# A change to a kernel

A Trainium2 kernel in raw Bass. Each change is traced through the code before it is run; then its result is given, and at the end why.

## The inputs

From the reference program:

~~~python
D_MODEL = 1024
BATCH = 1
SEQ = 1024
DEPTH = 1
CHUNK = 64
EPS = 1e-6
D_MIX = D_MODEL
CONV_K = 4
SSD_HEADS = 8
SSD_HEAD_DIM = 64
SSD_DIM = SSD_HEADS * SSD_HEAD_DIM
SSD_GROUPS = 2
SSD_STATE = 128
SSD_CONV_DIM = SSD_DIM + 2 * SSD_GROUPS * SSD_STATE
ATT_HEADS = 4
ATT_KV_HEADS = 2
ATT_HEAD_DIM = 64
ATT_DIM = ATT_HEADS * ATT_HEAD_DIM
ATT_KV_DIM = ATT_KV_HEADS * ATT_HEAD_DIM
WINDOW = 128
WIN_CHUNKS = WINDOW // CHUNK
GDN_HEADS = 4
GDN_HEAD_K = 64
GDN_HEAD_V = 64
GDN_KDIM = GDN_HEADS * GDN_HEAD_K
GDN_DIM = GDN_HEADS * GDN_HEAD_V
GDN_CONV_DIM = 2 * GDN_KDIM + GDN_DIM
FF = ((8 * D_MODEL // 3 + 255) // 256) * 256
IN_SIZES = (ATT_DIM, ATT_KV_DIM, ATT_KV_DIM,
            SSD_DIM, SSD_CONV_DIM, SSD_HEADS,
            GDN_CONV_DIM, GDN_DIM, GDN_HEADS, GDN_HEADS)
IN_COLS = sum(IN_SIZES)
GRID_W = 64
HEAD_DIM = 64
N_Q_HEADS = 8
N_KV_HEADS = 2
GQA_GROUP = N_Q_HEADS // N_KV_HEADS
ATTN_WIDTH = N_Q_HEADS * HEAD_DIM
Q_BLOCK = 128
CHUNK_2 = 128
def setup_inputs(seed=0):
    out = dict(first_inputs(seed))
    for name, value in second_inputs(seed + 1).items():
        if name != "x":
            out[name + "_2"] = value
    return out
def setup_inputs(seed=0):
    import zlib
    import numpy as np
    out = dict(_drawn_inputs(seed))
    spreads = {}
    factors = {'attn_sinks': 64.0,
     'ssd_conv_b': 5.304,
     'gdn_dt_bias': 33.688,
     'gdn_norm_w': 3.557,
     'norm_gain_2': 3.81,
     'q_gain_2': 8.0,
     'k_gain_2': 8.0,
     'ln_v_gain_2': 8.0,
     'ln_v_bias_2': 33.575,
     'b_spatial_2': 8.0,
     'b_merge_2': 8.0,
     'gdn_A_log': 8.0}
    for name, (base, spread) in spreads.items():
        noise = np.random.default_rng([zlib.crc32(name.encode()), seed]).standard_normal(out[name].shape)
        drawn = base * np.exp(spread * noise) if base else spread * noise
        out[name] = __import__('jax').numpy.asarray(drawn.astype(out[name].dtype))
    for name, factor in factors.items():
        out[name] = (out[name] * factor).astype(out[name].dtype)
    return out
~~~

## The kernel

This version passes the check below. Parts that the changes do not touch are left out, as marked.

~~~python
from contextlib import ExitStack
from itertools import islice
import numpy as np
import concourse.bass as bass
from concourse import mybir
F32 = mybir.dt.float32
F32R = mybir.dt.float32r
BF16 = mybir.dt.bfloat16
I32 = mybir.dt.int32
ALU = mybir.AluOpType
ACT = mybir.ActivationFunctionType
AX = mybir.AxisListType.X
P = 128
T = 1024
NT = T // P
# ... lines 16 to 25 left out
def consts_of_shapes():
# ... lines 27 to 38 left out
    c1 = np.concatenate([ident, upper, block, *levels, neg, *alibi], axis=1).astype(np.float32)
# ... lines 40 to 45 left out
    two = [np.tile(m, (1, 2)).reshape(NT, P, 2 * 64).transpose(1, 0, 2).reshape(P, NT * P) for m in (ct, st)]
    return np.ascontiguousarray(c1), np.ascontiguousarray(np.concatenate(two, 1).astype(np.float32))
# ... lines 48 to 89 left out
        add("w_in_2", 8, 0, [(O2_Q + 128 * j, 128)], [("q2", j)])
    add("w_in_2", 8, 0, [(O2_V, 128)], [("v2", 0)])
    add("w_in_2", 8, 0, [(O2_GA, 128)], [("ga", 0)])
    for o, kind in ((O2_VI, "vi"), (O2_GA, "ga"), (O2_U, "u2"), (O2_GB, "gb")):
        for j in range(kind == "ga", 4):
            add("w_in_2", 8, 0, [(o + 128 * j, 128)], [(kind, j)])
    for j in range(0, 8, 2):
        for s in range(2):
            add("w_in_2", 8, 0, [(O2_M + 128 * (j + s), 128)], [("sga", j + s)])
        for s in range(2):
            add("w_in_2", 8, 0, [(O2_M + 1024 + 128 * (j + s), 128)], [("sgb", j + s)])
        add("w_proj_attn_2", 4, 0, [(128 * j, 256)], [("ya", j), ("ya", j + 1)])
        add("w_proj_gmlp_2", 4, 0, [(128 * j, 256)], [("yb", j), ("yb", j + 1)])
    token_major("w_out_2", "wo2")
    return ws, units
NORMED = (3, 6, 7)
EXTRA = {("wo", (1, 2)): 4, ("wo", (1, 3)): 6}
MUL = (0, 3, 1, 2, 4, 6, 5)
ADD, SUB = ALU.add, ALU.subtract
DOWN = (
    ("M4", [(1, 1)], None, SUB, [(1, 0), (0, 0)], [(0, 0, None), (1, 0, None)]),
    ("M7", [(1, 0), (1, 1)], SUB, ADD, [(1, 0), (1, 1)], [(0, 0, ADD)]),
    ("M1", [(0, 0), (1, 1)], ADD, ADD, [(0, 0), (1, 1)], [(0, 0, ADD), (1, 1, None)]),
    ("M5", [(0, 0), (1, 0)], ADD, None, [(1, 1)], [(0, 1, None), (0, 0, SUB)]),
    ("M3", [(0, 0)], None, SUB, [(0, 1), (1, 1)], [(0, 1, ADD), (1, 1, ADD)]),
    ("M2", [(0, 1), (1, 1)], ADD, None, [(0, 0)], [(1, 0, ADD), (1, 1, SUB)]),
    ("M6", [(0, 1), (0, 0)], SUB, ADD, [(0, 0), (0, 1)], [(1, 1, ADD)]),
)
SIDE = (0, 2, 4, 6)
CLOSING = (6,)
PAIRS = tuple(range(9)) + (10, 9)
ND = len(PAIRS)
LAST = {(0, 0): 3, (0, 1): 4, (1, 0): 5, (1, 1): 6}
def f_home(p, m, t):
    if p == 0:
        return 156 + 4 * m + 2 * t, None
    if p == 10:
        return 108 + 4 * m + 2 * t, None
    if m == 1 and p < 9:
        return (172 if t else 188) + 2 * (p - 1), None
    if p < 3:
        return 164 + 4 * (p - 1) + 2 * t, None
    n = {(1, 1): 0, (0, 0): p - 2, (0, 1): p + 5, (1, 0): 15}[m, t]
    return (32 * (n // 4 % 2) + 16 + 4 * (n % 4) + 2 if n < 8 else 32 * (n // 4 % 2) + 4 * (n % 4) + 2), n
def schedule(units):
    by = {u["kind"]: n for n, u in enumerate(units)}
    s, late, begun = [], [], set()
    def begin(kds, before, between):
        begun.update(kds)
        s.extend(before + [("half", (by[kd], 0)) for kd in kds] + between + [("half", (by[kd], 1)) for kd in kds])
    def run(kinds, after=lambda kd: []):
# ... lines 141 to 147 stand in the diff
        late.clear()
    s.append(("cols", 0))
    begin([("conv", 0), ("conv", 1)], [("nsq", (0, 0)), ("norm", (0, 0))], [("nsq", (0, 1)), ("norm", (0, 1))])
    run([("conv", j) for j in range(14)], lambda kd: [(0, ("convT", kd[1]))] if kd[1] not in (6, 7) else [])
    run([("sm", 0)], lambda kd: [(0, ("smT", 0)), (1, ("prep", 0)), (2, ("acs", 0))])
    run([("z", j) for j in range(6)], lambda kd: [(0, ("zT", kd[1]))])
    run([("aq", 0), ("aq", 1), ("ak", 0)])
    run([("av", 0)], lambda kd: [(0, ("avT", 0))])
    flush()
    s += [("pa", 0), ("pa", 1), ("rk", 0)]
    for c in range(NT):
        s += [("rk", c + 1)] * (c + 1 < NT) + [("rj", c)] + [("pa", c + 2)] * (c + 2 < NT)
    steps = iter(range(31))
    s += [("sa", 0), ("as", 0), ("sg", 0), ("sa", 1), ("yo", 0)]
    for c in range(NT):
        more = c + 1 < NT
        if more:
            s += [("yd", c), ("ap", c), ("st", c), ("sg", c + 1), ("as", c + 1), ("ao", c), ("yo", c + 1)]
            s += [("sa", c + 2)] * (c + 2 < NT) + [("inv", n) for n in islice(steps, (5, 5, 5, 5, 5, 6, 0)[c])]
        else:
            s += [("gi", 0), ("gx", 0), ("yd", c), ("ap", c), ("ly", (0, 5)), ("gx", 1), ("st", c), ("lx", (0, 5)), ("ao", c)]
            s += [("ly", (0, 6)), ("ly", (1, 5)), ("lx", (0, 6)), ("lx", (1, 5)), ("uw", 0), ("gx", 2)]
    assert next(steps, None) is None
    def at(kind, c, lv=None):
        return [(kind, c if lv is None else (c, lv))] if 0 <= c < NT else []
    for c in range(NT):
        s += at("gx", c + 3) + at("ly", c + 1, 6) + at("r1", c) + at("ly", c + 2, 5) + at("lx", c + 1, 6) + at("r2", c)
        s += at("lx", c + 2, 5) + at("uw", c + 1)
        s += [("gn", n) for n in range(len(NORMED) - 1) if NORMED[n] == c] + [("sn", c)] * (c < 2)
    def tk(name, *parts):
        return [("tk", (name,) + x) for x in parts]
    s += [("mx", 0)] + tk("wo", (0, 0, 0), (0, 1, 0)) + [("gn", len(NORMED) - 1), ("mx", 1), ("load", 0)]
    s += tk("wo", (0, 0, 1), (0, 1, 1), (0, 2, 0), (0, 2, 1), (0, 3, 0), (0, 3, 1))
    s += tk("wo", (1, 0, 0), (1, 1, 0), (1, 2, 0), (1, 3, 0)) + [("rows", (0, 0)), ("resid", (0, 0)), ("nsq", (1, 0))]
    s += tk("wo", (1, 0, 1), (1, 1, 1), (1, 2, 1), (1, 3, 1)) + [("rows", (0, 1))]
    begin([("gate", 0), ("gate", 1)],
          [("norm", (1, 0)), ("load", 6), ("load", 7), ("nsq", (1, 1))],
          [("norm", (1, 1)), ("csum", 1), ("comb", 1)])
    s += [("csum", 0), ("comb", 0), ("csum", 2), ("comb", 2), ("csum", 4), ("csum", 3), ("unit", by["up", 0]), ("unit", by["up", 1]), ("comb", 3), ("comb", 4)]
    for p in range(1, NF // 2):
        s += [("mul", (by["gate", 2 * p], i)) for i in range(7)]
        s += [("mul", (by["up", 2 * p], i)) for i in range(7)]
    between = {(4, 2): [("load", 8)], (4, 6): [("dsq", (0, 0))], (5, 3): [("dsq", (0, 1))], (5, 4): [("rows", (1, 0))],
               (5, 5): [("res", 0)], (5, 6): [("res", 1)], (5, 7): [("res", 2)], (5, 8): [("res", 3)], (5, 9): [("nsq", (2, 0))], (6, 2): [("load", 9)], (6, 4): [("load", 1)],
               (6, 6): [("dsq", (1, 0))]}
    for i in range(7):
        for x in range(ND):
            s += [("dm", (i, x))] + [("de", (i - 1, x))] * (0 <= i - 1 not in CLOSING and x < 4) + between.get((i, x), [])
            s += [("nk", x - 2)] * (i == 6 and 2 <= x <= 9)
        if i in CLOSING:
# ... lines 198 to 201 left out
    run([("q2", j) for j in (4, 0, 1, 2, 3)], lambda kd: [(0, ("q2T", kd[1])), (1, ("q2B", kd[1]))])
# ... lines 203 to 235 left out
    s += tk("wo2", *((h, x, hf) for h, x, hf in ((0, 0, 0), (0, 0, 1), (0, 1, 0), (0, 1, 1), (0, 2, 0), (0, 2, 1), (0, 3, 0), (0, 3, 1))))
    s += tk("wo2", (1, 0, 0), (1, 0, 1), (1, 1, 0), (1, 1, 1), (1, 2, 0), (1, 3, 0)) + [("final", 0)]
    s += tk("wo2", (1, 2, 1), (1, 3, 1)) + [("final", 1)]
    return s
def products_of(item):
# ... lines 241 to 244 left out
    if kind == "tk":
# ... lines 246 to 250 left out
    return list(range({"cols": 1, "norm": 8, "mx": 8, "smT": 1, "acs": 1, "convT": 2, "zT": 2, "avT": 2, "q2T": 2, "q2B": 4, "v2T": 2, "viT": 2, "ln": 2, "a2x": 1, "a2v": 0 if kind != "a2v" or a[1] else 1, "a2o": 1,
                       "a2t": 1, "sp": 1, "ly": 1, "uw": 1, "pa": 1, "sg": 1, "yo": 1, "yd": 1, "st": 1, "r1": 1, "r2": 1,
                       "ap": 2, "ao": 1}.get(kind, 0)))
def build_program(nc, a, out):
# ... lines 255 to 257 left out
    made = [[x[1]] if x[0] == "unit" else [x[1][0]] if x[0] == "half" else [unit_of[x[1][0], x[1][1:3]]] if x[0] == "tk"
            else [x[1][0], x[1][0] + 1] for x in sched
            if x[0] == "unit" or x[0] in ("half", "tk") and x[1][-1] or x[0] == "mul" and x[1][1] == 0]
    assert sorted(sum(made, [])) == list(range(len(units)))
    prod, n = {}, 0
    for it in sched:
        for key in products_of(it):
# ... lines 265 to 267 left out
    for it in sched:
# ... lines 269 to 275 left out
        elif kind == "tk" and j[2] == 0 and j[3] == 0:
# ... lines 277 to 300 left out
        before = sorted({bank_last[b] for b in range(b0, b0 + width) if b in bank_last})
# ... lines 302 to 308 left out
    for x, it in enumerate(sched):
# ... lines 310 to 317 left out
        elif kind == "tk":
# ... lines 319 to 322 left out
    for it in sched:
        kind, j = it
        if kind in ("unit", "half", "tk"):
# ... lines 326 to 343 left out
        freed = sorted({slot_job[x] for x in range(s0, s0 + width) if x in slot_job})
# ... lines 345 to 347 left out
        jobs.append(dict(key=key, slot=s0, user=user, freed=[jobs[x]["user"] for x in freed]))
# ... lines 349 to 361 left out
    for it in sched:
        if it[0] == "tk" and it[1][2] < 3 and it == sched[place[unit_of[it[1][0], it[1][1:3]]]]:
# ... lines 364 to 367 left out
        key = jobs[n]["key"]
        return "dve" if isinstance(key, tuple) and key[0] == "dm" and key[1] in (1, 2, 6) else "pool"
    def weight_op(n):
        key = jobs[n]["key"]
        return DOWN[key[1]][3] if key[0] == "dm" else (ADD, ADD, None, None, ADD, SUB, SUB)[MUL[key[1]]]
    def sum_maker(n):
        key = jobs[n]["key"]
# ... lines 375 to 379 left out
        key, who = jobs[n]["key"], sum_maker(n)
# ... lines 381 to 408 left out
    with ctx:
        def sem(name):
            return ctx.enter_context(nc.semaphore(name))
        def sbuf(name, shape, kb, dt=F32):
            return nc.alloc_sbuf_tensor_at(name, [P] + list(shape), dt, offset=SBUF_BASE + int(kb * 1024), align_bytes=8)
# ... lines 414 to 441 left out
        rr = sbuf("rr", [64], 107.75)
# ... lines 443 to 480 left out
        nss_g = sbuf("nss_g", [NT, 4], 222.5)
        nrs_g = sbuf("nrs_g", [NT, 4], 222.625)
        Eg = [sbuf(f"Eg{i}", [4, P], 48 + 2 * i) for i in range(2)]
        kTp = [sbuf(f"kTp{i}", [4, P], 52 + 2 * i) for i in range(2)]
        kk = [sbuf(f"kk{i}", [2, P], 56 + i) for i in range(2)]
        kb = [sbuf(f"kb{i}", [256], 58 + i) for i in range(2)]
        md = [sbuf(f"md{i}", [4, P], 40 + 4 * i) for i in range(2)]
        E = [sbuf(f"E{i}", [8, P], 40 + 4 * i) for i in range(2)]
        xc = [sbuf(f"xc{i}", [2, 512], 48 + 4 * i) for i in range(2)]
        AB = sbuf("AB", [32, 32], 56)
        Sst = sbuf("Sst", [512], 60)
        mixs = [sbuf(f"mixs{i}", [512], 212.5 + 2 * i) for i in range(2)]
        zs = [sbuf(f"zs{i}", [512], 216.5 + 2 * i) for i in range(2)]
        X = [sbuf(f"X{i}", [4, P], 172 + 6 * i) for i in range(3)]
        XT = [sbuf(f"XT{i}", [4, P], 174 + 6 * i) for i in range(3)]
        Y = [sbuf(f"Y{i}", [4, P], 176 + 6 * i) for i in range(3)]
        uw = [sbuf(f"uw{i}", [512], 48 + 2 * i) for i in range(2)]
        kbv = [sbuf(f"kbv{i}", [3, 256], 40 + 4 * i) for i in range(2)]
        zg = sbuf("zg", [NT, 256], 195.5)
        vn = sbuf("vn", [256], 62)
        Sbd = sbuf("Sbd", [2, P], 63)
        o1 = sbuf("o1", [256], 211.5)
        tS = sbuf("tS", [2, P], 211.5)
        gsq = sbuf("gsq", [64], 221.1875)
        mo = sbuf("mo", [NT, D], 108)
        x1 = sbuf("x1", [NT, D], 140)
        gbc = sbuf("gbc", [D], 180)
        f_at = {(p, m, t): sbuf(f"f{p}_{m}{t}", [512], f_home(p, m, t)[0]) for p in range(1, NF // 2) for m in range(2) for t in range(2)}
        f0 = sbuf("f0", [2, T], 156)
        f_at.update({(0, m, t): f0[:, m, 512 * t:512 * t + 512] for m in range(2) for t in range(2)})
        ring = [[sbuf(f"ring{i}_{k}", [512], (116, 120, 97, 101)[i] + 2 * k, F32R) for k in range(2)] for i in range(4)]
        fsum = [sbuf(f"fsum{i}", [512], 212 + 2 * i) for i in range(2)]
        cmb = [[sbuf(f"cmb{q}_{i}", [4, 512], 108 + 16 * (1, 0, 2).index(q) + 8 * i, F32R) for i in range(2)] for q in range(3)]
        acc = sbuf("acc", [NT, D], 124)
        x1s = [sbuf("x1_first", [4, D], 188), sbuf("x1_second", [4, D], 172)]
        hfull = sbuf("hfull", [KD, T], 172)
        sg = [sbuf(f"sg{i}", [T], 204 + 4 * i) for i in range(2)]
        m1, m4, m3, ca = (sbuf(x, [512], 97 + 2 * i) for i, x in enumerate(("m1", "m4", "m3", "ca")))
        cb, cf = sbuf("cb", [512], 212), sbuf("cf", [512], 214)
        wsum = [sbuf(f"wsum{i}", [512], (216, 218, 210)[i]) for i in range(3)]
        bsum = [m1, m4, m3, ca]
        rsq = sbuf("rsq", [D], 212)
        rsq2 = sbuf("rsq2", [D], 204, BF16)
        gbc2 = sbuf("gbc2", [D], 206)
        sqo = sbuf("sqo", [512], 184)
        ssp = rr[:, 0:2 * NT].rearrange("p (c j) -> p c j", c=NT)
        aoT = sbuf("aoT", [4, T], 108)
        qp = sbuf("qp", [8, T], 124, F32R)
        kp = sbuf("kp", [2, 2, T], 156, F32R)
        vp = sbuf("vp", [NT, 2, P], 172, F32R)
# ... lines 531 to 536 stand in the diff
        rpd = sbuf("rpd", [NT, 2, 2, 64], 208)
        fold = sbuf("fold", [P], 216)
        qkg = sbuf("qkg", [2, 64], 216.5)
        Pb = [sbuf(f"Pb{i}", [T], 180 + 4 * i) for i in range(4)]
        PT = [[sbuf(f"PT{i}_{k}", [512], 196 + 4 * i + 2 * k, F32R) for k in range(2)] for i in range(4)]
        ot = sbuf("ot", [512], 212)
        ovt = [sbuf(f"ovt{i}", [256], 214 + i) for i in range(2)]
        uT = sbuf("uT", [4, T], 124)
        vv = sbuf("vv", [NT, 512], 140)
        gaT = sbuf("gaT", [3, T], 156)
        gaT0 = sbuf("gaT0", [T], 218.75)
        wsr = sbuf("wsr", [8, P], 188)
        wsT = sbuf("wsT", [8, P], 192)
        bsp = sbuf("bsp", [4, P], 196)
        lnp = sbuf("lnp", [2, 512], 198)
        lsq = sbuf("lsq", [512], 202)
        gbt = sbuf("gbt", [T], 204)
        spt = sbuf("spt", [4, P], 208)
        atT = [sbuf("at_hi", [4, T], 140, F32R), sbuf("at_lo", [4, T], 156, F32R)]
        gmT = [sbuf("gm_hi", [4, T], 172, F32R), sbuf("gm_lo", [4, T], 188, F32R)]
        yT = sbuf("yT", [KD, T], 108)
        sig = [[sbuf(f"sig{i}{k}", [T], 204 + 4 * (2 * i + k)) for k in range(2)] for i in range(2)]
        ob = sbuf("ob", [NT, D], 108)
        x2 = sbuf("x2", [NT, D], 140)
        sqf = sbuf("sqf", [512], 204)
        fgb = sbuf("fgb", [D], 172)
        G = [ctx.enter_context(nc.psum_tensor(f"gemm{i}", [P, T], F32)) for i in range(2)]
        S = [ctx.enter_context(nc.psum_tensor(f"side{i}", [P, 512], F32)) for i in range(4)]
        con_loaded, rest_loaded, small_loaded = sem("con_loaded"), sem("rest_loaded"), sem("small_loaded")
        x_loaded = [sem(f"x_loaded{i}") for i in range(NT)]
        raw_loaded = [sem(f"raw_loaded{i}") for i in range(4)]
        w_split = sem("w_split")
        pool_hi = sem("pool_hi")
        gemm_done = [sem(f"gemm_done{i}") for i in range(4)]
        gemm_read = [sem(f"gemm_read{i}") for i in range(4)]
        side_done = [sem(f"side_done{i}") for i in range(4)]
        side_read = [sem(f"side_read{i}") for i in range(4)]
        act_step, dve_step = sem("act_step"), sem("dve_step")
        N = {k: sem(k) for k in (
            "init_done", "md_ready", "ss_ready", "diag_ready", "hi_ready", "conv_acc", "conv_act", "sm_abs", "sm_exp", "inv_done", "x_exp",
            "sm_arg", "beta_ready", "da_ready", "eacs_ready", "prep_done", "att_max", "att_exp", "rec_kb",
            "rec_vn", "rec_S", "mix_ssd", "mix_gdn", "gated", "sq_gdn", "kbv_ready", "resid_done", "d_hi", "d_low", "d_sum", "d_used", "d_copied", "w_sum_v", "rope_done", "gb_used",
            "mean_done", "ln_done", "a2_max", "split_hi", "split_lo", "y_done", "yT_hi", "yT_lo", "final_done",
            "ga_gated", "pt_used", "fold_ready", "tok_sq", "kx_ready", "ed_ready", "o_summed", "sq_ssd",
            "ssd_rs", "gdn_rs", "pool_step", "sq_part", "rs_ready",
            "low_ready", "acc_gained", "comb_sum", "comb_add", "comb_hi", "comb_lo", "w_sum", "w_quarter_hi", "t_copied", "sg_ready", "f_made", "tok_used", "ob_sq", "ob_gained")}
        z_out = [sem(f"z_out{i}") for i in range(2)]
        z_in = [sem(f"z_in{i}") for i in range(2)]
        zg_in, a_out, a_in, x_out = (sem(x) for x in ("zg_in", "a_out", "a_in", "x_out"))
        x_in = [sem(f"x_in{c}") for c in range(NT)]
        f_out, f_in = sem("f_out"), [sem(f"f_in{i}") for i in range(2)]
        x2_out = [sem(f"x2_out{i}") for i in range(2)]
# ... lines 589 to 595 left out
        def unit_done(eng, n):
# ... lines 597 to 605 left out
            elif kd[0] in ("wo", "wo2"):
                side_product(eng, (("tk", (kd[0], kd[1][0], 0, 1)), 3))
            else:
                gemm_product(eng, n)
        def token_bank(name, h, c):
            return gemm_bank((name, h, c)) if c < 4 else S[prod[("tk", (name, h, 0, 1)), c - 4] % 4][:]
        def token_product(eng, name, h, c):
            if c < 4:
                gemm_product(eng, (name, h, c))
            else:
                side_product(eng, (("tk", (name, h, 0, 1)), c - 4))
            return token_bank(name, h, c)
        def tokens_consumed(eng, name, h, c):
            if c < 4:
                gemm_consumed(eng, (name, h, c))
            else:
                side_consumed(eng, (("tk", (name, h, 0, 1)), c - 4))
# ... lines 623 to 725 left out
        class Steps:
# ... lines 727 to 737 left out
            def frees_tokens(self, ins, name, h, c):
                if c < 4:
                    self.frees_gemm(ins, (name, h, c))
                else:
                    self.frees(ins, (("tk", (name, h, 0, 1)), c - 4))
# ... lines 743 to 750 left out
        def widen(ap, n):
            return ap.unsqueeze(2).to_broadcast([P, ap.shape[1], n])
# ... lines 753 to 759 left out
        def over(ap, m):
            return ap.unsqueeze(1).to_broadcast([P, m, ap.shape[1]])
# ... lines 762 to 771 left out
        def tok_dest(it, hf):
# ... lines 773 to 782 left out
            return vv[:, t, hslice(j)] if kind == "viT" else tok[:, t, :]
# ... lines 784 to 798 left out
        def _(sp):
# ... lines 800 to 851 left out
            for w in range(2, len(ws)):
# ... lines 853 to 875 left out
                if w in (down0 + 5, down0 + 12):
# ... lines 877 to 880 left out
                    for key, n in sorted(spilled.items(), key=lambda x: x[1]):
# ... lines 882 to 886 left out
        def _(pool):
# ... lines 888 to 914 left out
            for it in sched:
# ... lines 916 to 918 left out
                if kind == "tk" and j[0] == "wo2" and j[2] == 3:
# ... lines 920 to 936 left out
                elif kind == "pa":
# ... lines 938 to 947 left out
                    step(gp.tensor_tensor(md[z][:], over(upper, 4), widen(da[:, c, 8:12], P), ALU.mult), "md_ready")
# ... lines 949 to 952 left out
                    step(gp.tensor_tensor(h64(kb[z][:]), h64(qkv[:, c, 256:512]), widen(beta[:, c, :], 64), ALU.mult), "rec_kb")
                elif kind == "sa":
# ... lines 955 to 959 left out
                    step(gp.tensor_tensor(h64(xc[z][:, 0]), h64(xs[:, c, :]), widen(dts[:, c, 0:8], 64), ALU.mult))
                    pool.wait_ge(N["ed_ready"], NT + c + 1)
                    step(gp.tensor_tensor(h64(xc[z][:, 1]), h64(xc[z][:, 0]), widen(ed[:, c, 0:8], 64), ALU.mult), "kx_ready")
                elif kind == "st":
                    c, z = j, j % 2
                    step(gp.tensor_tensor(h64(xs[:, c, :]), h64(xs[:, c, :]), widen(dskip[:], 64), ALU.mult))
# ... lines 966 to 969 left out
                elif kind == "gx":
# ... lines 971 to 976 left out
                    step(gp.tensor_tensor(h64(kbv[z][:, 0, :]), v_, widen(beta[:, c, :], 64), ALU.mult))
                    step(gp.tensor_tensor(h64(kbv[z][:, 1, :]), k_, widen(bge[:, c, :], 64), ALU.mult))
                    step(gp.tensor_tensor(h64(kbv[z][:, 2, :]), k_, widen(ed[:, c, 8:12], 64), ALU.mult), "kbv_ready")
                elif kind == "gn":
                    pool.wait_ge(N["gdn_rs"], j + 1)
                    pool.wait_ge(zg_in, 16)
                    for c in range(NORMED[j - 1] + 1 if j else 0, NORMED[j] + 1):
                        o = h64(qkv[:, c, 0:256])
                        step(gp.tensor_tensor(o, o, widen(nrs_g[:, c, :], 64), ALU.mult))
                        step(gp.tensor_tensor(qkv[:, c, 0:256], qkv[:, c, 0:256], zg[:, c, :], ALU.mult), "mix_gdn")
        @block.tensor
        def _(pe):
# ... lines 989 to 1050 left out
            def tokens(name, h, j, hf):
# ... lines 1052 to 1062 left out
                for c in range(4 * hf, 4 * hf + 4):
                    if j == 0 and hf == 0:
                        banks_free(pe, (name, h, c))
                    elif j == 0:
                        bank((("tk", (name, h, 0, 1)), c - 4))
# ... lines 1068 to 1073 left out
                    if j == 3:
                        if hf == 0:
                            last.then_inc(gemm_done[gemm_use[name, h, c][1]], 1)
                        else:
                            done(last, (("tk", (name, h, 0, 1)), c - 4))
# ... lines 1079 to 1100 left out
            for it in sched:
# ... lines 1102 to 1106 left out
                elif kind == "tk":
# ... lines 1108 to 1151 left out
                elif kind == "acs":
# ... lines 1153 to 1156 left out
                    done(mm(b[:, 96:192], upper[:, P - 1:P].to_broadcast([P, P]), da[:].rearrange("p c h -> p (c h)"), start=True, stop=True), (it, 0))
# ... lines 1158 to 1204 left out
                elif kind in ("pa", "sa"):
                    c = j
                    for key in products_of(it):
# ... lines 1208 to 1217 left out
                        for h in range(4):
                            last = mm(b[:, hslice(h)], da[:, c, 4 * i + h:4 * i + h + 1].to_broadcast([P, P]), upper,
# ... lines 1220 to 1313 left out
                elif kind == "q2B":
                    pe.wait_ge(N["rope_done"], (j + 1) % 5 + 1)
                    for n in range(4):
                        b = bank((it, n))
                        for i in range(4):
                            last = tr(b[:, hslice(i)], rpd[:, 4 * (n % 2) + i, n // 2].rearrange("p a d -> p (a d)"), ident)
# ... lines 1320 to 1323 left out
                elif kind == "a2s":
                    c, h = j // 8, j % 8
                    if j == 0:
                        for s in range(4):
                            side_consumed(pe, (("q2B", 4), s))
                            side_consumed(pe, (("q2B", 3), s))
# ... lines 1330 to 1385 left out
        def _(act):
# ... lines 1387 to 1397 left out
            def squares(row, scratch, tiles, ready=lambda c: None):
                for c in tiles:
                    ready(c)
                    ins = af(scratch, row(c), ACT.Square, accum_out=ss[:, c:c + 1])
# ... lines 1402 to 1525 left out
            for it in sched:
# ... lines 1527 to 1549 left out
                elif kind == "tk":
                    name, h, x, hf = j
                    for c in range(4 * hf, 4 * hf + 4) if x == 3 else ():
                        if name == "wo":
                            b = token_product(act, name, h, c)
                            step(af(sqo[:], b, ACT.Square, accum_out=ssp[:, c, h:h + 1]), "sq_part")
                        else:
                            tokens_consumed(act, name, h, c)
                            step(af(sqf[:], ob[:, c, 512 * h:512 * h + 512], ACT.Square, accum_out=ssp[:, c, h:h + 1]), "ob_sq")
# ... lines 1559 to 1567 left out
                                step.frees(ins, (("dm", (0, 0)), c))
                            elif i == 0:
                                step(ins)
                            else:
                                step(ins, "d_copied")
                elif kind == "dsq":
                    t, h = j
                    for c in range(4):
                        down_consumed(act, LAST[j], c)
                        step(af(rsq2[:, 0:512], acc[:, 4 * t + c, 512 * h:512 * h + 512], ACT.Square, accum_out=ssp[:, 4 * t + c, h:h + 1]), "sq_part")
                elif (kind == "res" and j > 0) or it == ("nsq", (2, 0)):
                    c = j - 1 if kind == "res" else 3
                    act.wait_ge(N["resid_done"], 9 + c)
                    step(af(rsq2[:], norm_row(2, c), ACT.Square, accum_out=ss[:, c:c + 1]), "ss_ready" if c == 3 else None)
                elif kind == "nsq":
                    stage, hf = j
                    squares(lambda c: norm_row(stage, c), sq_scratch[stage][:], range(4 * hf, 4 * hf + 4),
                            lambda c: act.wait_ge(N["resid_done"], 8 * stage - 7 + c) if stage else act.wait_ge(x_loaded[c], 16))
                elif kind == "norm":
                    stage, hf = j
                    if it == ("norm", (0, 0)):
                        side_consumed(act, (("cols", 0), 0))
                    for k in range(KD):
                        b = side_product(act, (it, k))
                        g0 = 64 + 8 * stage + k
                        t = slice(hf * 512, hf * 512 + 512)
                        step(af(hT[0][:, k, t], b[:], ACT.Identity, scale=cols[:, g0:g0 + 1]), "hi_ready")
                elif kind == "nk":
                    gemm_product(act, it)
                    step(af(hT[0][:, j, 0:512], gemm_bank(it), ACT.Identity, scale=cols[:, 80 + j:81 + j]), "hi_ready")
                elif kind == "mx":
                    for k in range(KD):
                        b = side_product(act, (it, k))
                        dst = hT[0][:, k, j * 512:j * 512 + 512]
                        gain = mix_gain(k)
                        step(af(dst, b[:], ACT.Copy) if gain is None else af(dst, b[:], ACT.Identity, scale=gain), "hi_ready")
                elif kind == "smT":
                    act.wait_ge(small_loaded, 16 * 7)
                    step(af(easm[:], alog[:], ACT.Exp))
                    act.wait_ge(N["sm_abs"], 1)
                    step(af(sm[2][:], sm[1][:], ACT.Exp, scale=-1.0), "sm_exp")
                elif kind == "acs":
                    act.wait_ge(N["sm_arg"], 1)
                    step(af(beta[:], sm[3][:, :, 8:12], ACT.Exp), "beta_ready")
                    side_consumed(act, (it, 0))
                    step(af(eacs[:], nacs[:], ACT.Exp, scale=-1.0))
                    step(af(cd[:], cd[:], ACT.Exp), "eacs_ready")
                elif kind in tok_items:
                    if kind == "q2T" and j < 4:
                        act.wait_ge(N["rope_done"], j + 1)
# ... lines 1618 to 1624 stand in the diff
                        z_store(it, 1)
                elif kind == "as":
                    act.wait_ge(N["att_max"], j + 1)
                    g = gemm_bank(it)
                    for i in range(4):
                        ins = af(asb[:, i, :], g[:, 256 * i:256 * i + 256], ACT.Exp, bias=anm[:, i:i + 1], scale=0.125, accum_out=asum[:, i:i + 1])
                        if i < 3:
                            step(ins)
                        else:
                            step.frees_gemm(ins, it)
                    step(af(ads[:], ads[:], ACT.Exp), "att_exp")
                elif kind == "ap":
                    b = side_product(act, (it, 0))
                    if j > 0:
                        side_product(act, (("ao", j - 1), 0))
                    step.frees(af(apT[:, 0:2], b[:].rearrange("p (i s n) -> p i s n", i=2, s=2), ACT.Copy), (it, 0))
                    b = side_product(act, (it, 1))
                    step.frees(af(apT[:, 2:4], b[:].rearrange("p (i s n) -> p i s n", i=2, s=2), ACT.Copy), (it, 1))
                elif kind == "pa":
                    c, z = j, j % 2
                    if c == 0:
                        act.wait_ge(N["init_done"], 1)
                    if c >= 2:
                        side_consumed(act, (("rj", c - 2), "kq1"))
                    b = side_product(act, (it, 0))
                    step.frees(af(Eg[z][:], four(b), ACT.Exp), (it, 0))
                    step(af(ed[:, c, 8:12], Eg[z][:, :, P - 1], ACT.Copy), "ed_ready")
                elif kind == "sa":
                    c, z = j, j % 2
                    if c >= 2:
                        side_product(act, (("yd", c - 2), 0))
                    for i in range(2):
                        b = side_product(act, (it, f"bc{i}"))
                        for h in range(4):
                            ins = af(E[z][:, 4 * i + h, :], b[:, hslice(h)], ACT.Exp, bias=nacs[:, c, 4 * i + h:4 * i + h + 1])
                            if h < 3:
                                step(ins)
                            else:
                                step.frees(ins, (it, f"bc{i}"))
                    step(af(ed[:, c, 0:8], E[z][:, :, P - 1], ACT.Copy), "ed_ready")
                elif kind == "st":
                    c, z = j, j % 2
                    act.wait_ge(N["gated"], c + 1)
                    for g in range(2):
                        t = slice(256 * g, 256 * g + 256)
                        step(af(mixs[z][:, t], xs[:, c, t], ACT.Square, accum_out=nss_s[:, c, g:g + 1]), "sq_ssd" if g else None)
                elif kind == "sn":
                    act.wait_ge(N["ssd_rs"], j + 1)
                    for c in range(4 * j, 4 * j + 4):
                        for g in range(2):
                            x = xs[:, c, 256 * g:256 * g + 256]
                            step(af(x, x, ACT.Identity, scale=nrs_s[:, c, g:g + 1]), "mix_ssd" if g else None)
                elif kind == "r2":
                    act.wait_ge(N["o_summed"], j + 1)
                    for h in range(4):
                        step(af(gsq[:], qkv[:, j, 64 * h:64 * h + 64], ACT.Square, accum_out=nss_g[:, j, h:h + 1]), "sq_gdn" if h == 3 else None)
# ... lines 1681 to 1704 left out
                elif kind == "load":
# ... lines 1706 to 1725 left out
                    elif j in (1, 2):
                        t = slice(4 * j - 4, 4 * j)
                        act.wait_ge(N["resid_done"], 8 + 4 * j)
                        act.dma_start(x2_dram.rearrange("(c p) n -> p c n", p=P)[:, t], x1s[j - 1][:]).then_inc(x2_out[j - 1], 16)
# ... lines 1730 to 1732 left out
                        act.wait_ge(x2_out[0], 16)
# ... lines 1734 to 1753 left out
                elif kind == "q2B":
                    if j == 4:
                        act.wait_ge(x2_out[0], 16)
                        act.wait_ge(x2_out[1], 16)
# ... lines 1758 to 1814 left out
        def _(dve):
# ... lines 1816 to 1822 left out
            def rsqrt(dst, src, scale, name=None):
                x, t = nv[:, 0:src.shape[1]], nt_[:, 0:src.shape[1]]
                step(v.tensor_scalar(x, src, scale, EPS, ALU.mult, ALU.add))
                step(v.tensor_scalar(dst.bitcast(I32), x.bitcast(I32), -0.5, float(0x5F3759DF), ALU.mult, ALU.add))
                step(v.tensor_scalar(x, x, -0.5, None, ALU.mult))
                for i in range(3):
                    step(v.tensor_tensor(t, x, dst, ALU.mult))
                    step(v.tensor_tensor(t, t, dst, ALU.mult))
                    step(v.scalar_tensor_tensor(out=dst, in0=t, scalar=1.5, in1=dst, op0=ALU.add, op1=ALU.mult),
                         name if i == 2 else None)
# ... lines 1833 to 1840 left out
            def row_norms(hf, name=None):
                h4 = slice(4 * hf, 4 * hf + 4)
                step(v.reduce_sum(ss[:, h4], ssp[:, h4], axis=AX))
                rsqrt(rs[:, h4], ss[:, h4], 1.0 / D, name)
# ... lines 1845 to 1987 left out
            for it in sched:
# ... lines 1989 to 2036 left out
                elif kind == "tk":
# ... lines 2038 to 2050 left out
                elif kind == "nsq":
# ... lines 2052 to 2056 left out
                    rsqrt(rs[:, h4], ss[:, h4], 1.0 / D)
# ... lines 2058 to 2079 left out
                elif kind == "mx":
                    t = slice(j * 512, j * 512 + 512)
                    for k in range(KD):
                        b = side_product(dve, (it, k))
                        low(hT[1][:, k, t], b[:], hT[0][:, k, t], (it, k), mix_gain(k))
                elif kind == "smT":
                    x, t1, e, s, s2, p = (t[:] for t in sm)
                    b = side_product(dve, (it, 0))
                    dve.wait_ge(small_loaded, 16 * 7)
                    step.frees(v.tensor_tensor(x, b[:, 0:P].rearrange("p (c h) -> p c h", c=NT), over(bias16[:], NT), ALU.add), (it, 0))
                    step(v.tensor_scalar(t1, x, -1.0, None, ALU.mult))
                    step(v.tensor_tensor(t1, t1, x, ALU.max), "sm_abs")
                    dve.wait_ge(N["sm_exp"], 1)
                    step(v.tensor_scalar(s, e, 2.0, None, ALU.add))
                    step(v.reciprocal(s, s))
                    step(v.tensor_tensor(s, s, e, ALU.mult))
                    step(v.tensor_tensor(s2, s, s, ALU.mult))
                    step(v.tensor_scalar(p, s2, 1.0 / 19, None, ALU.mult))
                    for n in range(8, 0, -1):
                        step(v.scalar_tensor_tensor(out=p, in0=p, scalar=1.0 / (2 * n + 1), in1=s2, op0=ALU.add, op1=ALU.mult))
                    step(v.scalar_tensor_tensor(out=p, in0=p, scalar=1.0, in1=s, op0=ALU.add, op1=ALU.mult))
                    step(v.tensor_scalar(t1, x, 0.0, None, ALU.max))
                    step(v.scalar_tensor_tensor(out=dts[:], in0=p, scalar=2.0, in1=t1, op0=ALU.mult, op1=ALU.add))
                    step(v.tensor_tensor(s, x, dts[:], ALU.subtract), "sm_arg")
                    step(v.tensor_scalar(easm[:], easm[:], -1.0, None, ALU.mult))
                    step(v.tensor_tensor(da[:, :, 0:8], dts[:, :, 0:8], over(easm[:, 0:8], NT), ALU.mult))
                    step(v.tensor_tensor(da[:, :, 8:12], dts[:, :, 12:16], over(easm[:, 8:12], NT), ALU.mult), "da_ready")
                elif kind == "acs":
                    b = side_product(dve, (it, 0))
                    step(v.tensor_scalar(nacs[:].rearrange("p c h -> p (c h)"), b[:, 0:96], -1.0, None, ALU.mult))
                    step.frees(v.tensor_copy(cd[:].rearrange("p c h -> p (c h)"), b[:, 96:192]), (it, 0))
                elif kind in tok_items:
                    b = side_product(dve, (it, 1))
                    if kind == "zT" and j > 0:
                        dve.wait_ge(z_out[1], 16 * j)
                    step.frees(v.tensor_copy(tok_dest(it, 1), b[:].rearrange("p (c n) -> p c n", c=4)), (it, 1))
                    if kind == "q2T":
                        side_consumed(dve, (it, 0))
                        swapped = lambda t: t.rearrange("p c (g x n) -> p (c g) x n", x=2, n=16)
                        tk = tok[:].rearrange("p c (h d) -> p (c h) d", d=64)
                        sn = swapped(rope[:, 1])
                        if j == 4:
                            dve.wait_ge(rope_loaded, 16 * 3)
                        elif j == 0:
                            g = qkg[:, 0, :]
                            c16 = rope[:, 0].rearrange("p c (h d) -> p (c h) d", d=64)
                            step(v.tensor_tensor(c16, c16, over(g, 16), ALU.mult))
                            gx = g.rearrange("p (g x n) -> p g x n", x=2, n=16)
                            sg_ = rope[:, 1].rearrange("p c (h g x n) -> p (c h) g x n", h=2, g=2, x=2)
                            for x in range(2):
# ... lines 2130 to 2150 stand in the diff
                        for q in (8, 9, 10, 11):
                            side_consumed(dve, (("convT", q), h))
                    step(v.tensor_tensor(psq[:], qk, qk, ALU.mult))
                    step(v.reduce_sum(rr[:].rearrange("p (c h) -> p c h", c=NT), psq[:].rearrange("p c (h d) -> p c h d", d=64), axis=AX))
                    rsqrt(psq[:, 0, 0:64], rr[:], 1.0)
                    r = psq[:, 0, 0:64].rearrange("p (c h) -> p c h", c=NT)
                    step(v.tensor_scalar(r[:, :, 0:4], r[:, :, 0:4], 0.125, None, ALU.mult))
                    for c in range(NT):
                        q = qkv[:, c, 0:512].rearrange("p (h d) -> p h d", d=64)
                        step(v.tensor_tensor(q, q, widen(r[:, c, :], 64), ALU.mult))
                    step(v.memset(akT[:], 0.0))
                    step(v.memset(av[:, 0, :], 0.0), "prep_done")
                elif kind == "as":
                    gemm_product(dve, it)
                    step(v.reduce_max(amx[:], gemm_bank(it).rearrange("p (i n) -> p i n", i=4), axis=AX))
                    step(v.scalar_tensor_tensor(out=amx[:], in0=amx[:], scalar=0.125, in1=sinkb[:], op0=ALU.mult, op1=ALU.max))
                    step(v.tensor_scalar(anm[:], amx[:], -1.0, None, ALU.mult))
                    step(v.tensor_tensor(ads[:], sinkb[:], amx[:], ALU.subtract), "att_max")
                elif kind == "ap":
                    dve.wait_ge(N["att_exp"], j + 1)
                    step(v.tensor_tensor(aden[:], asum[:], ads[:], ALU.add))
                    step(v.reciprocal(aden[:], aden[:]))
                elif kind == "ao":
                    b = side_product(dve, (it, 0))
                    for p in range(2):
                        o = atts[:, j, :].rearrange("p (k q d) -> p q k d", k=2, q=2)[:, p]
                        s = b[:, 0:256].rearrange("p (k q d) -> p q k d", k=2, q=2)[:, p]
                        ins = v.tensor_tensor(o, s, widen(aden[:, 2 * p:2 * p + 2], 64), ALU.mult)
                        if p == 0:
                            step(ins)
                        else:
                            step.frees(ins, (it, 0))
                elif kind == "pa":
                    if j == 0:
                        for u in range(4):
                            gemm_product(dve, unit_of["av", 0] - u)
                        step(v.memset(kTp[0][:], 0.0))
                        step(v.memset(kTp[1][:], 0.0))
                        step(v.memset(Sbd[:], 0.0))
                        dve.wait_ge(rest_loaded, 16)
                        step(v.tensor_copy(identb[:], ident))
                        step(v.tensor_copy(negb[:], con[:, C_NEG:C_NEG + P]))
                        step(v.tensor_scalar(con[:, C_NEG:C_NEG + P], upper, -1.0, 1.0, ALU.mult, ALU.add))
                        step(v.tensor_scalar(alib[:].rearrange("p i n -> p (i n)"), con[:, C_ALI:C_END], 8.0, None, ALU.mult))
                        step(v.memset(hidden[:], NEG))
                        step(v.memset(Sst[:], 0.0), "init_done")
                elif kind == "rk":
                    b = side_product(dve, (it, "qT"))
                    step.frees(v.tensor_copy(qT[:, j], b[:, 0:256].rearrange("p (a n) -> p a n", a=2)), (it, "qT"))
                elif kind == "rj":
                    c, z = j, j % 2
                    dve.wait_ge(N["ed_ready"], c + 1)
                    for p in range(2):
                        b = side_product(dve, (it, f"kq{p}"))
                        e = Eg[z][:, 2 * p:2 * p + 2, :].unsqueeze(2).to_broadcast([P, 2, 2, P])
# ... lines 2206 to 2212 left out
                elif kind == "inv":
# ... lines 2214 to 2220 left out
                    step(v.tensor_tensor(t, AB[:, j, m:32].unsqueeze(2).to_broadcast([P, n, m]),
                                         Xb[:, j, 0:m].unsqueeze(1).to_broadcast([P, n, m]), ALU.mult))
# ... lines 2223 to 2225 left out
                elif kind == "sn":
                    dve.wait_ge(N["sq_ssd"], 4 * j + 4)
                    t = slice(4 * j, 4 * j + 4)
                    rsqrt(nrs_s[:, t].rearrange("p c g -> p (c g)"), nss_s[:, t].rearrange("p c g -> p (c g)"), 1.0 / 256, "ssd_rs")
# ... lines 2230 to 2233 left out
                elif kind == "gn":
                    dve.wait_ge(N["sq_gdn"], NORMED[j] + 1)
                    t = slice(NORMED[j - 1] + 1 if j else 0, NORMED[j] + 1)
                    rsqrt(nrs_g[:, t].rearrange("p c h -> p (c h)"), nss_g[:, t].rearrange("p c h -> p (c h)"), 1.0 / 64, "gdn_rs")
# ... lines 2238 to 2250 left out
                elif kind == "r1":
# ... lines 2252 to 2255 left out
                    step.frees(v.tensor_tensor(h64(o1[:]), h64(b[:, 256:512]), widen(eacs[:, c, 8:12], 64), ALU.mult), (it, 0))
# ... lines 2257 to 2264 left out
                elif kind == "yo":
# ... lines 2266 to 2271 left out
                    step.frees(v.tensor_tensor(h64(mixs[z][:]), h64(b[:]), widen(eacs[:, c, 0:8], 64), ALU.mult), (it, 0))
                    step(v.tensor_tensor(h64(Sst[:]), h64(Sst[:]), widen(cd[:, c, 0:8], 64), ALU.mult))
# ... lines 2274 to 2288 left out
                elif kind == "q2B":
# ... lines 2290 to 2306 left out
                elif kind == "ln":
# ... lines 2308 to 2311 left out
                    step(v.reduce_sum(mean[:], vv[:], axis=AX))
# ... lines 2313 to 2316 left out
                    rsqrt(rs[:], ss[:], 1.0 / 512)
# ... lines 2318 to 2321 left out
                elif kind == "a2s":
                    g = scores_product(dve, j)
                    mx, neg = a2m[:, j % 2:j % 2 + 1], a2m[:, 2 + j % 2:3 + j % 2]
                    step(v.reduce_max(mx, g[:], axis=AX))
# ... lines 2326 to 2330 left out
                elif kind == "a2o":
# ... lines 2332 to 2336 left out
                    step.frees(v.tensor_tensor(h64(ot[:, h * 64:h * 64 + P]), b[:, 0:256].rearrange("p (h n) -> p h n", h=2)[:, :, 0:64],
                                               widen(a2r[:], 64), ALU.mult), (it, 0))
# ... lines 2339 to 2380 left out
~~~

## The check

Each version is built for the chip and then run in the instruction-level simulator with its race detector on. The run must end, and the outputs must be finite and agree with the reference within bounds. A version can fail by a data race, a semaphore race, a deadlock, NaN or inf, wrong values, a read of memory that it has not written, or a refusal by the build. The simulator fills memory that was never written with NaN and refuses most reads of bytes that still belong to an earlier tile. The race detector takes semaphore waits and drains, with what follows from them, as order. Queue order serves between TensorE's matmuls and transposes, except in the row-tile case below; on another engine it does not order a compute instruction's write after an earlier compute instruction's read, whatever the distance. It also counts as data races, when nothing orders them, two engines on one PSUM bank and 32-partition quadrant, reads included; two matmuls from different row tiles of one tiling mode into one bank and quadrant; and two Pool instructions in which different Q7 cores both read or both write the same 16 partitions, the cores being counted from each operand's start partition. A wait on an engine's compute instruction covers its earlier compute instructions. Most reads of SBUF or PSUM bytes last written under another tensor's name are refused, padding included.

## Change 1, to the kernel above

~~~diff
--- before.py
+++ after.py
@@ -141,7 +141,7 @@
         for kd in kinds:
             if kd not in begun:
                 s.append(("unit", by[kd]))
-            s.extend([x for d, x in late if d <= 0])
+            s.extend(sorted((x for d, x in late if d <= 0), key=lambda x: x[0] == "q2B"))
             late[:] = [(d - 1, x) for d, x in late if d > 0] + list(after(kd))
     def flush():
         s.extend([it for _, it in sorted(late, key=lambda x: x[0])])
@@ -531,6 +531,7 @@
         st2 = [sbuf(f"st2_{i}", [T], 180 + 4 * i) for i in range(2)]
         st2q = [sbuf(f"st2q_{i}", [T], 108 + 4 * i) for i in range(2)]
         tok = sbuf("tok", [NT, P], 188)
+        sqs = sbuf("sqs", [NT, P], 180)
         rp1 = sbuf("rp1", [NT, P], 192)
         rope = sbuf("rope", [2, NT, P], 196)
         rp2 = sbuf("rp2", [NT, P], 204)
@@ -1618,7 +1619,9 @@
                     tokens_copied(it, 0)
                     if kind == "q2T":
                         side_consumed(act, (it, 1))
-                        step(af(rp2[:], tok[:], ACT.Square), "tok_sq")
+                        if j == 4:
+                            act.wait_ge(x2_out[1], 16)
+                        step(af(sqs[:], tok[:], ACT.Square), "tok_sq")
                     if kind == "zT":
                         z_store(it, 0)
                         side_consumed(act, (it, 1))
@@ -2130,21 +2133,22 @@
                                 for b2 in range(2):
                                     d = sg_[:, :, b2, x, :]
                                     step(v.tensor_tensor(d, d, over(gx[:, b2, 1 - x, :], 16), ALU.mult))
-                        dve.wait_ge(N["tok_sq"], (j + 1) % 5 + 1)
-                        step(v.reduce_sum(rr[:, 0:16], rp2[:].rearrange("p c (h d) -> p (c h) d", d=64), axis=AX))
-                        rsqrt(rr[:, 16:32], rr[:, 0:16], 1.0 / 64)
-                        step(v.tensor_tensor(tk, tk, widen(rr[:, 16:32], 64), ALU.mult))
                         if j == 4:
+                            dve.wait_ge(N["tok_sq"], 1)
                             step(v.tensor_tensor(tk, tk, over(qkg[:, 1, :], 16), ALU.mult))
                         step(v.tensor_tensor(rp1[:], tok[:], rope[:, 0], ALU.mult))
                         sw, ro = swapped(tok[:]), swapped(rp2[:])
                         for x in range(2):
                             step(v.tensor_tensor(ro[:, :, x, :], sw[:, :, 1 - x, :], sn[:, :, x, :], ALU.mult))
+                        step(v.tensor_tensor(rp1[:], rp1[:], rp2[:], ALU.add))
+                        dve.wait_ge(N["tok_sq"], (j + 1) % 5 + 1)
+                        step(v.reduce_sum(rr[:, 0:16], sqs[:].rearrange("p c (h d) -> p (c h) d", d=64), axis=AX))
+                        rsqrt(rr[:, 16:32], rr[:, 0:16], 1.0 / 64)
                         if j < 4:
                             side_product(dve, (("q2B", j - 1 if j else 4), 3))
-                        one, two = (t[:].rearrange("p c (h d) -> p (c h) d", d=64).unsqueeze(2).to_broadcast([P, 2 * NT, 2, 64])
-                                    for t in (rp1, rp2))
-                        step(v.tensor_tensor(rpd[:].rearrange("p c h a d -> p (c h) a d"), one, two, ALU.add), "rope_done")
+                        one = rp1[:].rearrange("p c (h d) -> p (c h) d", d=64).unsqueeze(2).to_broadcast([P, 2 * NT, 2, 64])
+                        two = rr[:, 16:32].unsqueeze(2).unsqueeze(3).to_broadcast([P, 2 * NT, 2, 64])
+                        step(v.tensor_tensor(rpd[:].rearrange("p c h a d -> p (c h) a d"), one, two, ALU.mult), "rope_done")
                 elif kind == "prep":
                     qk = qkv[:, :, 0:512]
                     for h in range(2):
~~~

### Trace

1. The hunks, in order.
 - `run`: the due entries of `late` are sorted stably so that every `q2B` entry follows the others. This touches the order on PE, ACT and DVE.
 - Allocation: `sqs`, [8,128] F32, 4 KiB at 180..184.
 - ACT `q2T`: the square goes to `sqs` instead of `rp2`. For j == 4 there is a new wait on `x2_out[1]`.
 - DVE `q2T`: the norm factor moves from `tok` to the final operation. The buffers are `tok`, `rp1`, `rp2`, `sqs`, `rr` and `rpd`; the semaphores are `tok_sq` and `rope_done`.

2. The new order. The run is (4, 0, 1, 2, 3), with `q2T` at delay 0 and `q2B` at delay 1.
 - After unit 4, late = q2T4(0), q2B4(1).
 - Unit 0 emits q2T4, leaving q2B4(0), q2T0(0), q2B0(1).
 - Unit 1 used to emit q2B4, q2T0; it now emits q2T0, q2B4.
 - Unit 2 emits q2T1, q2B0, and unit 3 emits q2T2, q2B1. The list then holds q2B2, q2T3, q2B3.
 - Other runs have no `q2B` in their lists, and the sort is stable, so they keep their order.

3. Can q2T0 now deadlock on DVE, which waits `side_product(dve, (("q2B", j - 1 if j else 4), 3))` for an item that comes later in its own program?
 - PE runs q2T0, then q2B4. q2B4 waits `rope_done` >= (4+1)%5+1 = 1, which q2T4 supplies.
 - Counting products from q2T4: q2T4 has 0, 1; q2T0 has 2, 3; q2B4 has 4..7. Modulo 4, q2B4 reuses the banks of those four.
 - They are freed by the ACT half copy and by DVE's `step.frees(v.tensor_copy(tok_dest(it, 1)...` at the head of q2T0, before DVE's wait.
 - ACT's q2T0 needs `rope_done` >= 1 only. PE can therefore finish q2B4 with DVE parked, and no cycle forms.

4. A middle trip, j = 1.
 - PE's q2T1 takes banks last used by q2B4. Their consumers stand before q2T1 in the ACT and DVE programs.
 - q2B0 waits `rope_done` >= 2, from q2T0. DVE in q2T1 waits for q2B0 product 3, whose four banks were held by q2B4's last two products and q2T1's pair, all released earlier.
 - The last trip, j = 3, waits for q2B2, which waits `rope_done` >= 4 from q2T2. The shape is the same.

5. Is `rpd` overwritten before its transposes are done? q2T0 writes it after q2B4 product 3, q2T1 after q2B0's, and so on. PE completes matmuls in program order, as the Trainium skill's TensorE page states, so product 3 covers 0..2. A transpose cannot see the next item's data.

6. Can the new ACT wait hang?
 - `x2_out[1]` is incremented by the ACT DMA in `load` 2, on this same ACT queue.
 - The printed q2B4 code already has `act.wait_ge(x2_out[1], 16)`. In the earlier kernel q2B4 was emitted inside this same run, whose `after` yields only `q2T` and `q2B`.
 - For that kernel to end, `load` 2 had to stand before the whole run. The wait in q2T4 is satisfiable.

7. First write of `sqs`, bytes 180..184. `x1_second` covers 172..188.
 - Its outgoing DMA reads those bytes, and the new wait for 16 closes that read. The DMA page requires the full 16, which is what is asked.
 - Its rows are normalised before the q2 GEMMs whose output q2T4 transposes are complete. ACT reaches the square after consuming those products.

8. Later `sqs` writes. ACT for j < 4 waits `rope_done` >= j + 1. The j = 0 write needs 1, the value set by q2T4's final multiply, which follows q2T4's `reduce_sum` of `sqs`. At j = 3 the value is 4, from q2T2. DVE reads after `tok_sq` >= (j+1)%5+1: 1 for j = 4, 2 for j = 0, 5 for j = 3. Every read finds bytes written under the name `sqs` by the same trip.

9. Another owner of 180..184: `st2_0`, [T], 180..184. Does it live during q2T?
 - A sibling `st2q` sits at 108..116. Each is one [128, 1024] block, the size of one unit's output, and the names suggest that q2 stages in `st2q` and later kinds in `st2`.
 - If a v2 unit is emitted while q2T3 is still in `late`, a staging write to `st2_0` could meet `sqs`. The lines after the run and the staging choice are left out, so this neither closes nor fails on printed lines. `Pb0` at 180 belongs to the later a2e and a2x items.

10. `rp2` (204..208) loses its ACT writer. Its first writer is now DVE's swapped multiply. `rsq2` at 204 was ACT scratch. In q2T4 DVE first waits `tok_sq` >= 1, an ACT instruction after that scratch work, so the overwrite is ordered. The x loop writes both halves of each 32 before the in-place add reads `rp2`.

11. Is `tok` changed under ACT's square?
 - For j = 4 the gain multiply into `tok` follows `dve.wait_ge(N["tok_sq"], 1)`, so the square sees raw values.
 - For j < 4 DVE only reads `tok` after its own copy. Every trip waits for its square before ending, so the next DVE copy into half 1 follows that read.
 - ACT's copy into half 0 waits for `rope_done`, after all DVE reads of `tok`.

12. Values and shapes.
 - The factor is one number per (token tile, head), 16 columns of `rr`. The rotation mixes only elements within one head of 64, so scaling afterwards is equivalent.
 - The sum of squares uses raw `tok`, as before. Gains are in `rope` for q and in `tok` for k, also as before.
 - `one` is [P,16,2,64]; `two` goes [P,16] to [P,16,1,1] and broadcasts to the same shape, as does `rpd` viewed as (c h).
 - All operands are SBUF F32 starting at partition 0, legal for VectorE, and `rr` holds 64 columns.

13. Weighing. The reorder, the counts and the algebra hold on the printed lines. The riskiest new access is ACT's first write of `sqs` over `x1_second`, closed by `act.wait_ge(x2_out[1], 16)`. The shared address with `st2_0` remains a doubt; if it bites, it would show as a data race or a refused read around q2T3. The forecast is a pass, with that reservation.

Verdict before the run: it passes the check (chance of passing: 60 in 100).

### Result

The version passed the check. It also gave the right result on a Trainium2 chip.

## Why change 1 passed

A near version failed with a data race:

~~~text
RaceCondition: Single-core race (core 0)
WRITE(sqs_263) without proper synchronization with prior op READ(x1_second_237) that updates x2_out1 to 16, but this WRITE only waited on x2_out1 >= 0. The prior op is SDMA packets on HWDGE queue of Activation (qActDynamicHW) engines 0,1,2,3,4,5,6,7,8,9,10,11,12,13,14,15 (#36 on engine 0).
Prior Instruction I-17667 : ACT DMACopy wait:S[resid_done]>=16 out=[dt.float32@x2_spill_set+524288:[[1024, 128], [131072, 4], [1, 1024]]] in=[dt.float32@x1_second_237_set:[[4096, 128], [1024, 4], [1, 1024]]] queue=qActDynamicHW mode=Copy oob_is_err=True cce_op=AluOpType.bypass single_packet=False ant_dge_precooked=True  update:S[x2_out1]+=16
[cut]
~~~

From that version to this one:

~~~diff
--- before.py
+++ after.py
@@ -1620,4 +1620,6 @@
                     if kind == "q2T":
                         side_consumed(act, (it, 1))
+                        if j == 4:
+                            act.wait_ge(x2_out[1], 16)
                         step(af(sqs[:], tok[:], ACT.Square), "tok_sq")
                     if kind == "zT":
~~~

The easiest place to break is ACT's first write of `sqs`. Its 4 KiB at 180 lie inside `x1_second`, which spans 172 to 188 and may still be on its way to `x2_dram`. That store is a DMA that ACT itself issues, with `.then_inc(x2_out[j - 1], 16)`. Its place earlier on ACT's queue does not show that it has finished reading; the Trainium skill's DMA page says that only the full 16 means that a transfer has landed. The line that orders the two is `act.wait_ge(x2_out[1], 16)` under `if j == 4`.

The near version differs by exactly that wait. Its message names the pair: WRITE of `sqs_263` against the store's READ of `x1_second_237` (I-17667), the write having waited only for `x2_out1 >= 0`. In the kernel before the change the square went to `rp2` at 204, outside `x1_second`, so the wait in `q2B` for j == 4 came early enough.

Later writes of `sqs` are ordered by `rope_done`, whose multiply follows the `reduce_sum`. The reorder does not deadlock: DVE's `q2T` 0 waits for `q2B` 4 product 3, and the four banks of `q2B` 4 come from `q2T` 4 and `q2T` 0. DVE frees its two before that wait, and ACT needs no more than `rope_done` >= 1 to free the others.

The trace in hindsight. The forecast was right. Step 7 decided it: it found the first `sqs` write over `x1_second` and closed it with the new wait, which the near run confirms; step 6 showed that this wait can be met. Recounted, the orders, bank reuse, `rope_done` and `tok_sq` values hold. Step 2's remark that other runs have no `q2B` in their lists is not supported: `run` leaves its last entries in `late`, which the next `run` or `flush` emits, and the lines after this run are left out. Step 9 guessed at staging from the names `st2` and `st2q`; the pass settles that no race or refused read arises there. Step 4 assumed the left-out `q2B` consumers, and step 7 the left-out link from normalised rows to the GEMM. The pass bears both out in the simulator.

To carry over. When scratch moves to bytes of a buffer that an outgoing DMA reads, check that the new first writer waits for that DMA's full 16, even if the same engine issued the DMA and an existing wait stands a little later in its program.
